# A change to a kernel

A Trainium2 kernel in raw Bass. Each change is traced through the code before it is run; then its result is given, and at the end why.

## The inputs

From the reference program:

~~~python
D_MODEL = 1024
BATCH = 1
SEQ = 256
DEPTH = 1
MLSTM_HEADS = 4
MLSTM_WIDTH = D_MODEL
MLSTM_HEAD_DIM = MLSTM_WIDTH // MLSTM_HEADS
MLSTM_CHUNK = 64
CONV_WIDTH = 4
ATTN_PATTERNS = ((128, 1), (512, 4), (2048, 16))
ATTN_GROUP_HEADS = 4
ATTN_HEAD_DIM = 128
ATTN_HEADS = ATTN_GROUP_HEADS * len(ATTN_PATTERNS)
ATTN_WIDTH = ATTN_HEADS * ATTN_HEAD_DIM
ATTN_OUT_WIDTH = ATTN_GROUP_HEADS * ATTN_HEAD_DIM
ATTN_BLOCK = 128
ALIBI_MAX_BIAS = 8.0
N_EXPERTS = 16
N_EXPERT_GROUPS = 4
EXPERTS_PER_GROUP = N_EXPERTS // N_EXPERT_GROUPS
TOP_K = 2
D_FF_EXPERT = 512
IN_SPLITS = (MLSTM_WIDTH, MLSTM_WIDTH, MLSTM_WIDTH, MLSTM_WIDTH, 2 * MLSTM_HEADS,
             ATTN_WIDTH, ATTN_WIDTH, ATTN_WIDTH, D_MODEL, D_MODEL)
IN_COLS = sum(IN_SPLITS)
EPS = 1e-6
kernel_name = "hybrid_mlstm_dilated_alibi_moe_block"
_drawn_inputs = setup_inputs
def setup_inputs(seed: int = 0) -> dict:
    key = jax.random.key(seed)
    ks = jax.random.split(key, 24)
    nrm = lambda k, shape, s: jax.random.normal(k, shape, jnp.float32) * s
    D, H = D_MODEL, MLSTM_HEADS
    i_b = nrm(ks[5], (DEPTH, H), 0.1)
    f_b = jnp.linspace(3.0, 6.0, H, dtype=jnp.float32)[None, :] + nrm(ks[6], (DEPTH, H), 0.1)
    return {
        "x": nrm(ks[0], (BATCH, SEQ, D), 1.0),
        "c": nrm(ks[1], (BATCH, D), 1.0),
        "ada_w": nrm(ks[2], (DEPTH, D, 6 * D), 0.5 * D ** -0.5),
        "ada_b": nrm(ks[3], (DEPTH, 6 * D), 0.02),
        "w_in": nrm(ks[4], (DEPTH, D, IN_COLS), D ** -0.5),
        "mlstm_conv": nrm(ks[7], (DEPTH, CONV_WIDTH, 2 * MLSTM_WIDTH), CONV_WIDTH ** -0.5),
        "mlstm_gate_b": jnp.concatenate([i_b, f_b], axis=-1),
        "mlstm_norm_g": 1.0 + nrm(ks[8], (DEPTH, MLSTM_WIDTH), 0.02),
        "w_branch_m": nrm(ks[9], (DEPTH, MLSTM_WIDTH, D), MLSTM_WIDTH ** -0.5),
        "w_branch_a": nrm(ks[10], (DEPTH, ATTN_OUT_WIDTH, D), ATTN_OUT_WIDTH ** -0.5),
        "w_out": nrm(ks[11], (DEPTH, D, D), D ** -0.5),
        "router_w": nrm(ks[12], (D, N_EXPERTS), D ** -0.5),
        "router_b": nrm(ks[13], (N_EXPERTS,), 0.01),
        "w_gate_e": nrm(ks[14], (DEPTH, N_EXPERTS, D, D_FF_EXPERT), D ** -0.5),
        "w_up_e": nrm(ks[15], (DEPTH, N_EXPERTS, D, D_FF_EXPERT), D ** -0.5),
        "w_down_e": nrm(ks[16], (DEPTH, N_EXPERTS, D_FF_EXPERT, D), D_FF_EXPERT ** -0.5),
        "norm_mix_g": 1.0 + nrm(ks[17], (DEPTH, D), 0.02),
        "norm_ffn_g": 1.0 + nrm(ks[18], (DEPTH, D), 0.02),
        "final_norm_g": 1.0 + nrm(ks[19], (D,), 0.02),
    }
def setup_inputs(seed=0):
    import zlib
    import numpy as np
    out = dict(_drawn_inputs(seed))
    spreads = {}
    factors = {'mlstm_norm_g': 8.0, 'norm_mix_g': 5.663, 'norm_ffn_g': 2.811, 'final_norm_g': 2.838}
    for name, (base, spread) in spreads.items():
        noise = np.random.default_rng([zlib.crc32(name.encode()), seed]).standard_normal(out[name].shape)
        drawn = base * np.exp(spread * noise) if base else spread * noise
        out[name] = __import__('jax').numpy.asarray(drawn.astype(out[name].dtype))
    for name, factor in factors.items():
        out[name] = (out[name] * factor).astype(out[name].dtype)
    return out
~~~

## The kernel

This version passes the check below. Parts that the changes do not touch are left out, as marked.

~~~python
import math
from contextlib import ExitStack
import concourse.bass as bass
from concourse import mybir
ALU = mybir.AluOpType
ACT = mybir.ActivationFunctionType
F32 = mybir.dt.float32
F32R = mybir.dt.float32r
I32 = mybir.dt.int32
AX_X = mybir.AxisListType.X
P = 128
D = 1024
KT = D // P
T = 256
TT = T // P
NB = 512
KB = 4
EPS = 1e-6
NEG = -1e30
MH, MD = 4, 256
AH, AD, AG = 12, 128, 3
AM = AH // AG
PATTERNS = ((128, 1), (512, 4), (2048, 16))
NE, FF = 16, 512
GROUPS, PER = 4, 4
SLOTS = 64
VISITS = T // SLOTS
RAW, RING = 4, 3
IF_AT = 4 * D
IF_N = 2 * MH
IN_GROUPS = (
# ... lines 32 to 40 left out
GROUP_LIST = IN_GROUPS + [("bm", 0, True), ("bm", NB, True), ("ba", 0, True), ("ba", NB, True),
                          ("wo", 0, False), ("wo", NB, False)]
EARLY = 3
BLOCKS = [(_g, _h * KB, _h == 0, _h == 1) for _h in range(2) for _g in range(EARLY)]
# ... lines 45 to 48 left out
LAST_BLOCK = {g: b for b, (g, _, _, end) in enumerate(BLOCKS) if end}
NBLK = len(BLOCKS)
BLK_IN = 2 * len(IN_GROUPS)
AHEAD = RING - 1
CONV_AT = {3: (0, 0), 4: (0, 1), 5: (1, 0), 6: (1, 1), 7: (2, 0), 8: (3, 0), 9: (3, 1), 10: (2, 1)}
WIF_AT = 6
GATES_AT, CUMSUM_AT, GATE_T_AT, GATE_BACK_AT = 9, 11, 12, 13
SCORE_M_AT = [14 + 2 * h for h in range(MH)]
VALUE_M_AT = [15 + 2 * h for h in range(MH)]
M_SCALE_AT = 22
MASKS_AT = 24
SCORE_A_AT = [28, 31, 34, 37]
TURN_A_AT = [30, 33, 36, 39]
VALUE_A_AT = [31, 34, 37, 40]
M_OUT_AT = 35
M_TURN_AT = [BLK_IN - 2, BLK_IN - 1]
FFN_COL_AT, SHIFT_LOGIT_AT = (42, 43), 44
BCAST_AT = {45: 0, 46: 3}
ADA_FIRST = 8
ADA_REST = 16
ADA_AT = {s: ADA_FIRST + i for i, s in enumerate([12, 13, 14, 15, 17, 18, 19, 21, 22, 23, 25, 26, 27, 30, 33, 36])}
FIRST = ([("ada", a) for a in range(4)] + [("w", 0), ("w", 1), ("ada", 4), ("ada", 5), ("w", 2), ("ada", 6), ("ada", 7),
                                           ("w", 3)])
STREAM = [item for item in FIRST if item[0] == "w"]
# ... lines 73 to 77 left out
POS = {item: n for n, item in enumerate(STREAM)}
QUADS = NE // 4
PAIRS = NE // 2
RSLOTS = 19
CHUNKS = 2 * PAIRS * 6
PARTS = [(matrix, half) for matrix in ("gate", "up", "down") for half in range(2)]
NPART = len(PARTS)
def build(nc, A, out):
    with ExitStack() as ctx:
        base = (nc.sbuf_base + 63) // 64 * 64
        ctx.enter_context(nc.sbuf_tensor("arena", [P, (nc.sbuf_usable_end - base) // 4 - 32], F32))
        K = 1024
        def at(name, kib, shape, dt=F32):
            return nc.alloc_sbuf_tensor_at(name, shape, dt, offset=base + int(kib * K))
        small_at = [192 * K]
        def small(name, shape, dt=F32):
            n = 4
            for s in shape[1:]:
                n *= s
            t = nc.alloc_sbuf_tensor_at(name, shape, dt, offset=base + small_at[0])
            small_at[0] += (n + 31) // 32 * 32
            assert base + small_at[0] <= nc.sbuf_usable_end - 256, (name, small_at[0])
            return t
        def sem(name):
            return ctx.enter_context(nc.semaphore(name))
# ... lines 103 to 132 left out
        ring = [at(f"ring{i}", k, [P, KB * FF]) for i, k in enumerate(
            [140, 148, 192, 96, 176, 80, 88] + last_raw[0:2] + [112, 104] + last_raw[2:4]
            + [32 + 8 * ((NBLK - 3) % RING), 56 + 8 * ((NBLK - 3) % RING), 32 + 8 * ((NBLK - 2) % RING),
               56 + 8 * ((NBLK - 2) % RING), 32 + 8 * ((NBLK - 1) % RING), 56 + 8 * ((NBLK - 1) % RING)])]
# ... lines 137 to 140 left out
        xg_hi = at("xg_hi", 120, [P, TT, D], F32R)
# ... lines 142 to 145 left out
        last_squares = at("last_squares", 138, [P, NB])
        y_hi_e = at("y_hi_e", 164, [P, D], F32R)
# ... lines 148 to 150 left out
        he_t = at("he_t", 172, [P, FF // P, 2 * SLOTS])
        scat = [at("scat0", 174, [P, T], F32R), at("scat1", 175, [P, T], F32R)]
        result = at("result", 120, [P, TT, D])
        fin_g = at("fin_g", 188, [P, D])
# ... lines 155 to 177 left out
        st = small("st", [P, 40])
# ... lines 179 to 191 left out
        many = small("many", [P, 2])
        many_i = small("many_i", [P, 2], I32)
        ps = [ctx.enter_context(nc.psum_tensor(f"ps{i}", [P, 512], F32)) for i in range(8)]
# ... lines 195 to 201 left out
        consts_ready, acc_zero = sem("consts_ready"), sem("acc_zero")
        pool_step, act_step, dve_step = sem("pool_step"), sem("act_step"), sem("dve_step")
        pe_side, act_side, dve_side = sem("pe_side"), sem("act_side"), sem("dve_side")
        qk_ready = sem("qk_ready")
        x_again, fin_loaded = sem("x_again"), sem("fin_loaded")
        ring_loaded = [sem(f"ring_loaded{i}") for i in range(RSLOTS)]
        chunk_used = sem("chunk_used")
        xg_split = sem("xg_split")
        onehot_ready, slots_turned, gathered, xe_act, xe_dve, scat_ready, scattered = (sem(n) for n in (
            "onehot_ready", "slots_turned", "gathered", "xe_act", "xe_dve", "scat_ready", "scattered"))
        sg_ready, he_ready, he_turned, he_t_ready, y_out, y_hi_ready, y_split = (sem(n) for n in (
            "sg_ready", "he_ready", "he_turned", "he_t_ready", "y_out", "y_hi_ready", "y_split"))
        moe_done, out_ready, stored = (sem(n) for n in ("moe_done", "out_ready", "stored"))
        order = {"pe": [], "act": [], "dve": []}
        def plan():
            pe, act, dve = order["pe"], order["act"], order["dve"]
            pe += ["vec_t", "x_t", "mod_col0"]
            act += ["c_silu", "x_ss", "x_sqrt", "x_norm", "x_up"] + [f"u_hi0_{k}" for k in range(KB)]
            dve += ["x_var", "x_rms", "vec", "chan0", "u_f32_0"] + [f"u_lo0_{k}" for k in range(KB)]
# ... lines 221 to 276 left out
                if s == LAST_BLOCK[25]:
                    dve += ["x1_0"]; act.append("x1_ss0")
                if s == LAST_BLOCK[25] + 1:
                    pe.append("x1_turn0"); act.append("x1_turned0")
            pe += ["wo_t0", "x1_turn1_t0", "x1_turn1_t1", "logits", "rank_sums"]
            act += ["x1_ss1_t0", "x1_turned1_t0", "x1_ss1_t1", "x1_turned1_t1", "x1_sqrt", "scores", "xg_hi0", "xg_hi1"]
            dve += ["x1_1_t0", "x1_1_t1", "x1_var", "x1_rms", "logits_all", "picked", "ranks", "many",
                    "x2_var0", "x2_var1"]
            act += ["x2_ss0", "x2_sqrt0", "x2_ss1", "x2_sqrt1"]
        plan()
        side_sem = {"pe": pe_side, "act": act_side, "dve": dve_side}
        where = {n: (e, i + 1) for e, names in order.items() for i, n in enumerate(names)}
        made = {"pe": 0, "act": 0, "dve": 0}
        def after(eng, *events):
            for e in events:
                engine, count = where[e]
                eng.wait_ge(side_sem[engine], count)
        def event(ins, name):
            engine, count = where[name]
            made[engine] += 1
            assert made[engine] == count, (name, made[engine], count)
            ins.then_inc(side_sem[engine], 1)
        def stepper(eng, s):
            count = [0]
            def step(ins):
                count[0] += 1
                ins.then_inc(s, 1)
                eng.wait_ge(s, count[0])
            return step
        conv_order = [g for g, half in CONV_AT.values() if half == 1]
        def evac_engine(g):
            return "dve" if GROUP_LIST[g][0] in ("qk", "bm", "ba", "wo") else "act"
        def banks_of(g):
            n = g if g < EARLY else (g - EARLY) % 2
            return 2 * n, 2 * n + 1
        def evacuated(eng, g):
            e = evac_engine(g)
            groups = [x for x in range(len(GROUP_LIST)) if evac_engine(x) == e]
            if e == "dve":
                groups = conv_order + groups[len(conv_order):]
            eng.wait_ge(evac_dve if e == "dve" else evac_act, groups.index(g) + 1)
        def raw_here(eng, item):
            n = POS[item]
            eng.wait_ge(raw_loaded[n % RAW], 16 * (n // RAW + 1))
            return raw[n % RAW]
        def used_up(eng, item):
            kind, n = item
            if kind == "w":
                eng.wait_ge(lo_ready, n + 1)
            else:
                eng.wait_ge(ada_done, n + 1)
        def block_source(item):
            kind, n = item
            if kind == "ada":
                h, k = (n - ADA_FIRST) // KT, (n - ADA_FIRST) % KT
                return A["ada_w"][0].rearrange("(p k) (a n) -> p k a n", k=KT, n=NB)[:, k, KB * (h + 1):KB * (h + 2), :]
            g, k0, _, _ = BLOCKS[n]
            name, c, _ = GROUP_LIST[g]
            w = {"bm": "w_branch_m", "ba": "w_branch_a", "wo": "w_out"}.get(name, "w_in")
            return A[w][0].rearrange("(k p) n -> p k n", p=P)[:, k0:k0 + KB, c:c + NB]
        def hm_bank(h, k):
            return ps[(0, 1, 4, 5)[2 * h + k // 2]][:, (k % 2) * T:(k % 2 + 1) * T]
# ... lines 339 to 341 left out
        def _(sp):
# ... lines 343 to 345 left out
            def load(slot, p, part, e):
                matrix, half = PARTS[part]
                w = matrices[matrix][(2 * p + e) % NE].rearrange("(k p) n -> p k n", p=P)
                k = w.shape[1] // 2
                sp.dma_start(ring[slot][:].rearrange("p (k n) -> p k n", k=k), w[:, half * k:(half + 1) * k, :]
                             ).then_inc(ring_loaded[slot], 16)
            def load_chunk(n):
                load(n % RSLOTS, n // (2 * NPART), n // 2 % NPART, n % 2)
# ... lines 354 to 394 left out
                    used_up(sp, ("w", NBLK - 13 + n))
                if n in (13, 15, 17):
                    sp.wait_ge(block_done, NBLK - 2 + (n - 13) // 2)
                load_chunk(n)
            after(sp, "logits")
            sp.dma_start(fin_g[:], A["final_norm_g"].rearrange("(a n) -> a n", a=1).broadcast_to([P, D])).then_inc(fin_loaded, 16)
            for n in range(RSLOTS, CHUNKS):
                sp.wait_ge(chunk_used, n - RSLOTS + 1)
                load_chunk(n)
            after(sp, "many")
            again = sp.value_load(many_i[0:1, 0:1], min_val=0, max_val=1)
            with sp.If(again == 1):
                with sp.Fori(0, VISITS - 1) as v:
                    for p in range(PAIRS):
                        sp.wait_ge(chunk_used, CHUNKS * v + (CHUNKS + 2 * p * NPART))
                        for part in range(NPART):
                            for e in range(2):
                                load(2 * part + e, p, part, e)
            for t in range(TT):
                for h in range(2):
                    sp.wait_ge(out_ready, 2 * t + h + 1)
                    sp.dma_start(out[0, t * P:(t + 1) * P, h * NB:(h + 1) * NB], result[:, t, h * NB:(h + 1) * NB]
                                 ).then_inc(stored, 16)
            sp.wait_ge(stored, 32 * TT)
        @block.gpsimd
        def _(pool):
            step = stepper(pool, pool_step)
            step(nc.gpsimd.memset(ones[:], 1.0))
            step(nc.gpsimd.memset(neg_tri[:], 0.0))
            nc.gpsimd.affine_select(out=ident[:], in_=neg_tri[:], compare_op=ALU.not_equal, fill=1.0, base=0,
                                    pattern=[[-1, P]], channel_multiplier=1).then_inc(consts_ready, 1)
            nc.gpsimd.affine_select(out=tri_le[:], in_=ones[:], compare_op=ALU.is_ge, fill=0.0, base=0,
                                    pattern=[[1, P]], channel_multiplier=-1).then_inc(consts_ready, 1)
            pool.wait_ge(consts_ready, 2)
            nc.gpsimd.affine_select(out=neg_tri[:], in_=neg_tri[:], compare_op=ALU.is_ge, fill=NEG, base=0,
                                    pattern=[[1, P]], channel_multiplier=-1).then_inc(consts_ready, 1)
            nc.gpsimd.iota(dist_i, pattern=[[-1, T]], base=P, channel_multiplier=1).then_inc(consts_ready, 1)
            nc.gpsimd.memset(mod[:], 0.0).then_inc(acc_zero, 1)
            after(pool, "a_prob3")
            nc.gpsimd.iota(slot_id, pattern=[[1, SLOTS]], base=0, channel_multiplier=0,
                           allow_small_or_imprecise_dtypes=True).then_inc(consts_ready, 1)
            nc.gpsimd.affine_select(out=tri_lt, in_=ones[:], compare_op=ALU.is_ge, fill=0.0, base=-1,
                                    pattern=[[1, P]], channel_multiplier=-1).then_inc(consts_ready, 1)
        @block.scalar
        def _(act):
            A_ = nc.scalar.activation
            step = stepper(act, act_step)
            def split_hi(b):
                src = raw_here(act, ("w", b))
                if b == 2:
                    act.wait_ge(ada_done, 5)
                if b >= RING:
                    act.wait_ge(block_done, b - RING + 1)
                nc.scalar.copy(hi[b % RING][:], src[:]).then_inc(hi_ready, 1)
# ... lines 449 to 473 left out
            def u_split_hi(j):
                after(act, "x_up", f"chan{j}")
                for k in range(KB * j, KB * (j + 1)):
                    ins = A_(u_hi[:, k, :], x_t[:, k, :], ACT.Identity, scale=chan[:, 2, k:k + 1], bias=chan[:, 0, k:k + 1])
                event(ins, f"u_hi{j}")
# ... lines 479 to 607 left out
            for t in range(TT):
                event(A_(xg_hi[:, t, :], x_res[:, t, :], ACT.Copy, scale=st[:, 14 + t:15 + t]), f"xg_hi{t}")
            def fill_xe(kb, cols, bank):
                for kk in (2 * kb, 2 * kb + 1):
                    ins = A_(xe_t[:, kk, 0:cols], ps[bank][:, (kk % 2) * T:(kk % 2) * T + cols], ACT.Identity,
                             scale=ffn_col[:, 1, kk:kk + 1], bias=ffn_col[:, 0, kk:kk + 1])
                ins.then_inc(xe_act, 1)
            def gate_silu(n):
                act.wait_ge(chunk_used, 2 * (n * NPART + 2))
                A_(sg[:], ps[4][:], ACT.Silu).then_inc(sg_ready, 1)
            def turn_out(n):
                act.wait_ge(he_turned, n + 1)
                nc.scalar.copy(he_t[:], ps[6][:].rearrange("p (k s) -> p k s", k=FF // P)).then_inc(he_t_ready, 1)
            def round_y(n):
                for h in range(2):
                    act.wait_ge(y_out, 2 * n + 1 + h)
                    nc.scalar.copy(y_hi_e[:, h * NB:(h + 1) * NB], y_e[:, h * NB:(h + 1) * NB]).then_inc(y_hi_ready, 1)
            for kb in (0, 2):
                act.wait_ge(gathered, kb + 1)
                fill_xe(kb, 4 * SLOTS, 4 + kb)
            for p in range(PAIRS):
                if p:
                    round_y(p - 1)
                gate_silu(p)
                turn_out(p)
                if p % 2 and p < PAIRS - 1:
                    for kb in (0, 2):
                        act.wait_ge(gathered, 4 * (p // 2 + 1) + kb + 1)
                        fill_xe(kb, 4 * SLOTS, 4)
            after(act, "many")
            again = act.value_load(many_i[0:1, 0:1], min_val=0, max_val=1)
            with act.If(again == 1):
                with act.Fori(0, (VISITS - 1) * PAIRS) as i:
                    for h in range(2):
                        act.wait_ge(y_out, 2 * i + (2 * PAIRS - 1 + h))
                        nc.scalar.copy(y_hi_e[:, h * NB:(h + 1) * NB], y_e[:, h * NB:(h + 1) * NB]).then_inc(y_hi_ready, 1)
                    for kb in (0, 2):
                        act.wait_ge(gathered, 4 * i + (4 * QUADS + kb + 1))
                        fill_xe(kb, 2 * SLOTS, 7)
                    act.wait_ge(chunk_used, 2 * NPART * i + (CHUNKS + 4))
                    A_(sg[:], ps[4][:], ACT.Silu).then_inc(sg_ready, 1)
                    act.wait_ge(he_turned, i + (PAIRS + 1))
                    nc.scalar.copy(he_t[:], ps[6][:].rearrange("p (k s) -> p k s", k=FF // P)).then_inc(he_t_ready, 1)
                round_y(VISITS * PAIRS - 1)
            with act.If(again == 0):
                round_y(PAIRS - 1)
            A_(st[:, 31:32], st[:, 2:3], ACT.Sqrt)
            for t in range(TT):
                for h in range(2):
                    act.wait_ge(moe_done, 2 * h + t + 1)
                    ins = A_(last_squares[:], ps[2 * t + h][:], ACT.Square, scale=1.0 / 32.0,
                             accum_out=st[:, 16 + 2 * t + h:17 + 2 * t + h])
                    if h == 0:
                        step(ins)
                event(ins, f"x2_ss{t}")
                after(act, f"x2_var{t}")
                event(A_(st[:, 32 + t:33 + t], st[:, 20 + t:21 + t], ACT.Sqrt), f"x2_sqrt{t}")
        @block.vector
        def _(dve):
            V = nc.vector
            step = stepper(dve, dve_step)
            ramp = rt[:, 15, 0, :]
            def split_lo(b):
                dve.wait_ge(hi_ready, b + 1)
                if b == 2:
                    dve.wait_ge(ada_done, 6)
                src = raw[POS[("w", b)] % RAW]
                V.tensor_tensor(lo[b % RING][:], src[:], hi[b % RING][:].bitcast(F32), ALU.subtract
                                ).then_inc(lo_ready, 1)
# ... lines 677 to 703 left out
            def inv_rms(ss, var, name):
                event(V.tensor_scalar(var, ss, 1.0 / D, EPS, ALU.mult, ALU.add), name)
# ... lines 706 to 709 left out
            after(dve, "c_silu")
            def modulate(j, bank):
                after(dve, "vec", f"mod_col{j}")
                half = slice(KB * j, KB * (j + 1))
                step(V.tensor_tensor(chan[:, 0:2, half], ps[bank][:, 0:2 * KT].rearrange("p (a k) -> p a k", a=2)[:, :, half],
                                     vec[:, 80:96].rearrange("p (a k) -> p a k", a=2)[:, :, half], ALU.add))
                event(V.scalar_tensor_tensor(out=chan[:, 2, half], in0=chan[:, 1, half], scalar=1.0,
                                             in1=vec[:, 64 + KB * j:68 + KB * j], op0=ALU.add, op1=ALU.mult), f"chan{j}")
                after(dve, "x_up", f"chan{j}")
                for k in range(KB * j, KB * (j + 1)):
                    ins = V.tensor_scalar(u_f32[:, k, :], x_t[:, k, :], chan[:, 2, k:k + 1], chan[:, 0, k:k + 1],
                                          ALU.mult, ALU.add)
                event(ins, f"u_f32_{j}")
            def split_first():
                after(dve, "u_f32_0")
                for k in range(KB):
                    after(dve, f"u_hi0_{k}")
                    event(V.tensor_tensor(u_lo[:, k, :], u_f32[:, k, :], u_hi[:, k, :].bitcast(F32), ALU.subtract), f"u_lo0_{k}")
            def u_split_lo(j):
                after(dve, f"u_f32_{j}", f"u_hi{j}")
                half = slice(KB * j, KB * (j + 1))
                event(V.tensor_tensor(u_lo[:, half, :], u_f32[:, half, :], u_hi[:, half, :].bitcast(F32), ALU.subtract),
                      f"u_lo{j}")
# ... lines 733 to 967 left out
            def one_hot_first(src3, best, key, dst3, width, pick=ALU.is_equal):
                step(V.tensor_reduce(best, src3, AX_X, ALU.max))
                for t in range(TT):
                    ins = V.scalar_tensor_tensor(out=key[:, t, :], in0=src3[:, t, :], scalar=best[:, t:t + 1],
                                                 in1=ramp[:, 0:width], op0=ALU.is_equal, op1=ALU.mult)
                step(ins)
                step(V.tensor_reduce(best, key, AX_X, ALU.max))
                step(V.tensor_tensor(dst3, key, best.unsqueeze(2).broadcast_to([P, TT, width]), pick))
# ... lines 976 to 987 left out
            event(V.tensor_tensor(rt[:, PICK], rt[:, OH1], rt[:, OH2], ALU.add), "picked")
# ... lines 989 to 1005 left out
            def build_onehot(q):
                for t in range(TT):
                    ins = V.tensor_tensor(
                        onehot[:, t, :].rearrange("p (e s) -> p e s", e=4),
                        slot_id.unsqueeze(1).broadcast_to([P, 4, SLOTS]),
                        slot_tab[:, t, 4 * q:4 * q + 4].unsqueeze(2).broadcast_to([P, 4, SLOTS]), ALU.is_equal)
                ins.then_inc(onehot_ready, 1)
            def fill_xe(kb, cols, bank):
                for kk in (2 * kb, 2 * kb + 1):
                    ins = V.tensor_scalar(xe_t[:, kk, 0:cols], ps[bank][:, (kk % 2) * T:(kk % 2) * T + cols],
                                          ffn_col[:, 1, kk:kk + 1], ffn_col[:, 0, kk:kk + 1], ALU.mult, ALU.add)
                ins.then_inc(xe_dve, 1)
            def gate_y():
                for h in range(2):
                    ins = V.tensor_tensor(y_e[:, h * NB:(h + 1) * NB], ps[6 + h][:], mod[:, 3, h * NB:(h + 1) * NB], ALU.mult)
                    ins.then_inc(y_out, 1)
            def split_y(h):
                cols = slice(h * NB, (h + 1) * NB)
                V.tensor_tensor(y_lo_e[:, cols], y_e[:, cols], y_hi_e[:, cols].bitcast(F32), ALU.subtract).then_inc(y_split, 1)
            def take_slots(side):
                V.tensor_copy(scat[side][:], ps[7][:, 0:T])
                for s in range(2):
                    rows_s = slice(64 * s, 64 * s + 64)
                    ins = V.tensor_copy(w_slot[rows_s, side:side + 1], ps[7][rows_s, T + s:T + s + 1])
                ins.then_inc(scat_ready, 1)
            def weigh(side):
                V.scalar_tensor_tensor(out=he[:], in0=ps[5][:], scalar=w_slot[:, side:side + 1], in1=sg[:],
                                       op0=ALU.mult, op1=ALU.mult).then_inc(he_ready, 1)
            dve.wait_ge(consts_ready, 6)
            build_onehot(0)
            for t in range(TT):
                after(dve, f"xg_hi{t}")
                V.scalar_tensor_tensor(out=xg_lo[:, t, :], in0=x_res[:, t, :], scalar=st[:, 14 + t:15 + t],
                                       in1=xg_hi[:, t, :].bitcast(F32), op0=ALU.mult, op1=ALU.subtract).then_inc(xg_split, 1)
            event(V.tensor_scalar(many_i[:, 0:1], many[:, 0:1], float(SLOTS), None, ALU.is_gt), "many")
            for kb in (1, 3):
                dve.wait_ge(gathered, kb + 1)
                fill_xe(kb, 4 * SLOTS, 4 + kb)
            for p in range(PAIRS):
                if p:
                    dve.wait_ge(chunk_used, 2 * p * NPART)
                    gate_y()
                    for h in range(2):
# ... lines 1049 to 1055 left out
                dve.wait_ge(sg_ready, p + 1)
                dve.wait_ge(chunk_used, 2 * (p * NPART + 4))
                weigh(p % 2)
                if p % 2 and p < PAIRS - 1:
                    for kb in (1, 3):
                        dve.wait_ge(gathered, 4 * (p // 2 + 1) + kb + 1)
                        fill_xe(kb, 4 * SLOTS, 5)
            dve.wait_ge(chunk_used, CHUNKS)
            gate_y()
            after(dve, "many")
            again = dve.value_load(many_i[0:1, 0:1], min_val=0, max_val=1)
            for h in range(2):
                dve.wait_ge(y_hi_ready, 2 * PAIRS - 1 + h)
                split_y(h)
            with dve.If(again == 1):
                with dve.Fori(0, (VISITS - 1) * PAIRS) as i:
                    V.tensor_copy(w_pair[:], comb_tab[:, :, bass.ds(2 * i + NE, 2)])
                    for t in range(TT):
                        for s in range(2):
# ... lines 1075 to 1080 left out
                    dve.wait_ge(scattered, i + 1)
                    dve.wait_ge(slots_turned, i + (PAIRS + 1))
                    take_slots(1)
                    dve.wait_ge(scat_ready, i + (PAIRS + 1))
                    dve.wait_ge(sg_ready, i + (PAIRS + 1))
                    dve.wait_ge(chunk_used, 2 * NPART * i + (CHUNKS + 8))
                    weigh(1)
                    dve.wait_ge(chunk_used, 2 * NPART * i + (CHUNKS + 2 * NPART))
                    gate_y()
                    for h in range(2):
                        dve.wait_ge(y_hi_ready, 2 * i + (2 * PAIRS + 1 + h))
                        split_y(h)
            dve.wait_ge(fin_loaded, 16)
            for t in range(TT):
                after(dve, f"x2_ss{t}")
                event(V.tensor_scalar(st[:, 20 + t:21 + t], st[:, 16 + 2 * t:17 + 2 * t], st[:, 17 + 2 * t:18 + 2 * t], EPS,
                                      ALU.add, ALU.add), f"x2_var{t}")
                after(dve, f"x2_sqrt{t}")
                step(V.reciprocal(st[:, 34 + t:35 + t], st[:, 32 + t:33 + t]))
                for h in range(2):
                    ins = V.scalar_tensor_tensor(out=result[:, t, h * NB:(h + 1) * NB], in0=ps[2 * t + h][:],
                                                 scalar=st[:, 34 + t:35 + t], in1=fin_g[:, h * NB:(h + 1) * NB],
                                                 op0=ALU.mult, op1=ALU.mult)
                    ins.then_inc(out_ready, 1)
        @block.tensor
        def _(pe):
            mm, tr = nc.tensor.matmul, nc.tensor.transpose
            pe.wait_ge(consts_ready, 2)
            def mod_columns(j, bank):
                pe.wait_ge(ada_done, 4 * (j + 1))
                for m in range(2):
                    for c in range(KB):
                        n = KT * m + KB * j + c
                        ins = mm(ps[bank][:, n:n + 1], acc_a[:, m, (KB * j + c) * P:(KB * j + c + 1) * P], ones[:, 0:1],
                                 start=(m == 0 and c == 0), stop=True, skip_group_check=True)
                event(ins, f"mod_col{j}")
# ... lines 1117 to 1127 left out
            def logits(t, h):
                for k in range(KB):
                    ins = mm(ps[4][:, t * NE:(t + 1) * NE], x_res_t[h][:, k, t * P:(t + 1) * P], rw_scaled[:, KB * h + k, :],
                             start=(t == 0 and h == 0 and k == 0), stop=(h == 1 and k == KB - 1), skip_group_check=True)
                return ins
# ... lines 1133 to 1325 left out
            def start_sums(t, h):
                mm(ps[2 * t + h][:], ident[:], x_res[:, t, h * NB:(h + 1) * NB], start=True, stop=False, skip_group_check=True)
            evacuated(pe, 26)
            for t in range(TT):
                for h in range(2):
                    start_sums(t, h)
            def keep_busy(n):
                for _ in range(n):
                    mm(ps[7][:], xg_hi[:, 0, 0:P], xg_hi[:, 0, 0:NB], start=True, stop=True)
            after(pe, "xg_hi0")
            keep_busy(8)
            after(pe, "logits_all", "picked")
            pe.wait_ge(consts_ready, 6)
            pick = rt[:, 9]
            mm(ps[4][:, 0:TT * NE], tri_lt, pick, start=True, stop=False, skip_group_check=True)
            mm(ps[4][:, NE:3 * NE], ones[:], pick[:, 0, :].unsqueeze(1).broadcast_to([P, TT, NE]), start=False, stop=False,
               skip_group_check=True)
            event(mm(ps[4][:, TT * NE:(TT + 1) * NE], ones[:], pick[:, 1, :], start=False, stop=True, skip_group_check=True),
                  "rank_sums")
            def gather_part(kb, cols, bank, parts=(0, 1)):
                for kk in (2 * kb, 2 * kb + 1):
                    dst = ps[bank][:, (kk % 2) * T:(kk % 2) * T + cols]
                    for part in parts:
                        x = (xg_hi, xg_lo)[part]
                        for t in range(TT):
                            ins = mm(dst, x[:, t, kk * P:(kk + 1) * P], onehot[:, t, 0:cols],
                                     start=(part == 0 and kk % 2 == 0 and t == 0), stop=(part == 1 and t == TT - 1),
                                     skip_group_check=True)
                if parts[-1] == 1:
                    ins.then_inc(gathered, 1)
            def gate_or_up(bank, half, slots, col):
                for k in range(KB):
                    kk = KB * half + k
                    for s in range(2):
                        w = ring[slots[s]][:].rearrange("p (k n) -> p k n", k=KB)
                        ins = mm(ps[bank][64 * s:64 * s + 64, :], xe_t[:, kk, col + s * SLOTS:col + (s + 1) * SLOTS], w[:, k, :],
                                 start=(kk == 0), stop=(kk == KT - 1))
                        if k == KB - 1:
                            ins.then_inc(chunk_used, 1)
            def down(half, slots):
                for h in range(2):
                    for k in range(2):
                        kk = 2 * half + k
                        for s in range(2):
                            w = ring[slots[s]][:].rearrange("p (k n) -> p k n", k=2)
                            ins = mm(ps[6 + h][64 * s:64 * s + 64, :], he_t[:, kk, s * SLOTS:(s + 1) * SLOTS],
                                     w[:, k, h * NB:(h + 1) * NB], start=(kk == 0), stop=(kk == FF // P - 1))
                            if k == 1 and h == 1:
                                ins.then_inc(chunk_used, 1)
            def turn_slots(col, weights):
                for t in range(TT):
                    tr(ps[7][:, t * P:(t + 1) * P], onehot[:, t, col:col + 2 * SLOTS].bitcast(F32), ident[:])
                for t in range(TT):
                    ins = mm(ps[7][:, T:T + 2], onehot[:, t, col:col + 2 * SLOTS].bitcast(F32), weights[:, t, :],
                             start=(t == 0), stop=(t == TT - 1))
                ins.then_inc(slots_turned, 1)
            def turn_he():
                for k in range(FF // P):
                    ins = tr(ps[6][:, k * P:(k + 1) * P], he[:, k * P:(k + 1) * P], ident[:])
                ins.then_inc(he_turned, 1)
            def scatter(side, t, halves=(0, 1)):
                for h in halves:
                    for y in (y_hi_e, y_lo_e):
                        ins = mm(ps[2 * t + h][:], scat[side][:, t * P:(t + 1) * P], y[:, h * NB:(h + 1) * NB],
                                 start=False, stop=False, skip_group_check=True)
                return ins
            def group_slots(g):
                slots = [(2 * g + e) % RSLOTS for e in range(2)]
                for e in range(2):
                    pe.wait_ge(ring_loaded[slots[e]], 16 * ((2 * g + e) // RSLOTS + 1))
                return slots
            keep_busy(3)
# ... lines 1398 to 1404 left out
            for p in range(PAIRS):
                col = (p % 2) * 2 * SLOTS
                for half in range(2):
                    if p % 2 == 0:
                        pe.wait_ge(xe_act, 2 * (p // 2) + (half + 1 if p == 0 else 2))
                        pe.wait_ge(xe_dve, 2 * (p // 2) + (half + 1 if p == 0 else 2))
                    else:
                        pe.wait_ge(sg_ready, p)
# ... lines 1413 to 1433 left out
                    pe.wait_ge(xe_act, 2 * q + 1)
                    gather_part(2, 4 * SLOTS, 4)
                    pe.wait_ge(xe_dve, 2 * q + 1)
                    gather_part(3, 4 * SLOTS, 5)
                pe.wait_ge(scat_ready, p + 1)
                pe.wait_ge(he_t_ready, p + 1)
                for half in range(2):
                    down(half, group_slots(p * NPART + 4 + half))
            after(pe, "many")
            again = pe.value_load(many_i[0:1, 0:1], min_val=0, max_val=1)
            with pe.If(again == 1):
                with pe.Fori(0, (VISITS - 1) * PAIRS) as i:
                    pe.wait_ge(y_split, 2 * i + 2 * PAIRS)
                    pe.wait_ge(scat_ready, i + PAIRS)
                    scatter(1, 0)
                    scatter(1, 1).then_inc(scattered, 1)
                    pe.wait_ge(onehot_ready, i + (QUADS + 1))
                    for kb in range(4):
                        if kb > 1:
                            pe.wait_ge(xe_act if kb == 2 else xe_dve, 2 * i + (2 * QUADS + 1))
                        gather_part(kb, 2 * SLOTS, 5 if kb % 2 else 7)
                    pe.wait_ge(xe_act, 2 * i + (2 * QUADS + 2))
                    pe.wait_ge(xe_dve, 2 * i + (2 * QUADS + 2))
                    for e in range(2 * NPART):
                        pe.wait_ge(ring_loaded[e], 16 * i + 16 * ((CHUNKS - 1 - e) // RSLOTS + 2))
                    for half in range(2):
                        gate_or_up(4, half, (2 * half, 2 * half + 1), 0)
                    turn_slots(0, w_pair)
                    for half in range(2):
                        gate_or_up(5, half, (4 + 2 * half, 5 + 2 * half), 0)
                    pe.wait_ge(he_ready, i + (PAIRS + 1))
                    turn_he()
                    pe.wait_ge(scat_ready, i + (PAIRS + 1))
                    pe.wait_ge(he_t_ready, i + (PAIRS + 1))
                    for half in range(2):
                        down(half, (8 + 2 * half, 9 + 2 * half))
                pe.wait_ge(y_split, 2 * VISITS * PAIRS)
            for h in range(2):
                pe.wait_ge(y_split, 2 * PAIRS - 1 + h)
                for t in range(TT):
                    scatter(1, t, (h,)).then_inc(moe_done, 1)
_INS = ["x", "c", "ada_w", "ada_b", "w_in", "mlstm_conv", "mlstm_gate_b", "mlstm_norm_g", "w_branch_m", "w_branch_a",
        "w_out", "router_w", "router_b", "w_gate_e", "w_up_e", "w_down_e", "norm_mix_g", "norm_ffn_g", "final_norm_g"]
_OUTS = [((1, 256, 1024), "float32")]
def kernel(**inputs):
    import numpy as _np
    import concourse.bacc as _bacc
    from concourse import mybir as _mybir
# ... lines 1482 to 1484 left out
    for name in _INS:
        a = _np.ascontiguousarray(inputs[name])
        arrays[f"in_{name}_dram"] = a
        aps[name] = nc.dram_tensor(f"in_{name}_dram", a.shape, _mybir.dt.from_np(a.dtype), kind="ExternalInput").ap()
    shape, dtype = _OUTS[0]
    out = nc.dram_tensor("out_0_dram", shape, _mybir.dt.from_np(_np.dtype(dtype)), kind="ExternalOutput").ap()
# ... lines 1491 to 1494 left out
~~~

## The check

Each version is built for the chip and then run in the instruction-level simulator with its race detector on. The run must end, and the outputs must be finite and agree with the reference within bounds. A version can fail by a data race, a semaphore race, a deadlock, NaN or inf, wrong values, a read of memory that it has not written, or a refusal by the build. The simulator fills memory that was never written with NaN and refuses most reads of bytes that still belong to an earlier tile.

## Change 1, to the kernel above

~~~diff
--- before.py
+++ after.py
@@ -205,13 +205,14 @@
         qk_ready = sem("qk_ready")
         x_again, fin_loaded = sem("x_again"), sem("fin_loaded")
         ring_loaded = [sem(f"ring_loaded{i}") for i in range(RSLOTS)]
+        last_loaded = [sem(f"last_loaded{e}") for e in range(2)]
         chunk_used = sem("chunk_used")
         xg_split = sem("xg_split")
         onehot_ready, slots_turned, gathered, xe_act, xe_dve, scat_ready, scattered = (sem(n) for n in (
             "onehot_ready", "slots_turned", "gathered", "xe_act", "xe_dve", "scat_ready", "scattered"))
         sg_ready, he_ready, he_turned, he_t_ready, y_out, y_hi_ready, y_split = (sem(n) for n in (
             "sg_ready", "he_ready", "he_turned", "he_t_ready", "y_out", "y_hi_ready", "y_split"))
-        moe_done, out_ready, stored = (sem(n) for n in ("moe_done", "out_ready", "stored"))
+        moe_done, out_act, out_dve, stored = (sem(n) for n in ("moe_done", "out_act", "out_dve", "stored"))
         order = {"pe": [], "act": [], "dve": []}
         def plan():
             pe, act, dve = order["pe"], order["act"], order["dve"]
@@ -281,7 +282,7 @@
             pe += ["wo_t0", "x1_turn1_t0", "x1_turn1_t1", "logits", "rank_sums"]
             act += ["x1_ss1_t0", "x1_turned1_t0", "x1_ss1_t1", "x1_turned1_t1", "x1_sqrt", "scores", "xg_hi0", "xg_hi1"]
             dve += ["x1_1_t0", "x1_1_t1", "x1_var", "x1_rms", "logits_all", "picked", "ranks", "many",
-                    "x2_var0", "x2_var1"]
+                    "x2_g0", "x2_g1", "x2_var0", "x2_rms0", "x2_var1", "x2_rms1"]
             act += ["x2_ss0", "x2_sqrt0", "x2_ss1", "x2_sqrt1"]
         plan()
         side_sem = {"pe": pe_side, "act": act_side, "dve": dve_side}
@@ -398,9 +399,25 @@
                 load_chunk(n)
             after(sp, "logits")
             sp.dma_start(fin_g[:], A["final_norm_g"].rearrange("(a n) -> a n", a=1).broadcast_to([P, D])).then_inc(fin_loaded, 16)
-            for n in range(RSLOTS, CHUNKS):
+            for n in range(RSLOTS, CHUNKS - 4):
                 sp.wait_ge(chunk_used, n - RSLOTS + 1)
                 load_chunk(n)
+            def load_columns(slot, e, h, q_of, done):
+                w = matrices["down"][NE - 2 + e].rearrange("(k p) n -> p k n", p=P)
+                for q in q_of:
+                    sp.dma_start(ring[slot][:].rearrange("p (k n) -> p k n", k=KB)[:, 2 * q:2 * q + 2, :],
+                                 w[:, 2 * q:2 * q + 2, h * NB:(h + 1) * NB]).then_inc(done, 16)
+            for e in range(2):
+                n = CHUNKS - 4 + e
+                sp.wait_ge(chunk_used, n - RSLOTS + 1)
+                w = matrices["down"][NE - 2 + e].rearrange("(k p) n -> p k n", p=P)
+                sp.dma_start(ring[n % RSLOTS][:].rearrange("p (k n) -> p k n", k=KB), w[:, :, 0:NB]
+                             ).then_inc(ring_loaded[n % RSLOTS], 16)
+            for q in range(2):
+                for e in range(2):
+                    n = CHUNKS - 2 + e
+                    sp.wait_ge(chunk_used, n - RSLOTS + 1)
+                    load_columns(n % RSLOTS, e, 1, (q,), last_loaded[e] if q else ring_loaded[n % RSLOTS])
             after(sp, "many")
             again = sp.value_load(many_i[0:1, 0:1], min_val=0, max_val=1)
             with sp.If(again == 1):
@@ -412,7 +429,7 @@
                                 load(2 * part + e, p, part, e)
             for t in range(TT):
                 for h in range(2):
-                    sp.wait_ge(out_ready, 2 * t + h + 1)
+                    sp.wait_ge(out_dve if h else out_act, t + 1)
                     sp.dma_start(out[0, t * P:(t + 1) * P, h * NB:(h + 1) * NB], result[:, t, h * NB:(h + 1) * NB]
                                  ).then_inc(stored, 16)
             sp.wait_ge(stored, 32 * TT)
@@ -634,6 +651,7 @@
                     for kb in (0, 2):
                         act.wait_ge(gathered, 4 * (p // 2 + 1) + kb + 1)
                         fill_xe(kb, 4 * SLOTS, 4)
+            A_(st[:, 31:32], st[:, 2:3], ACT.Sqrt)
             after(act, "many")
             again = act.value_load(many_i[0:1, 0:1], min_val=0, max_val=1)
             with act.If(again == 1):
@@ -651,7 +669,6 @@
                 round_y(VISITS * PAIRS - 1)
             with act.If(again == 0):
                 round_y(PAIRS - 1)
-            A_(st[:, 31:32], st[:, 2:3], ACT.Sqrt)
             for t in range(TT):
                 for h in range(2):
                     act.wait_ge(moe_done, 2 * h + t + 1)
@@ -662,6 +679,9 @@
                 event(ins, f"x2_ss{t}")
                 after(act, f"x2_var{t}")
                 event(A_(st[:, 32 + t:33 + t], st[:, 20 + t:21 + t], ACT.Sqrt), f"x2_sqrt{t}")
+            for t in range(TT):
+                after(act, f"x2_g{t}", f"x2_rms{t}")
+                A_(result[:, t, 0:NB], result[:, t, 0:NB], ACT.Copy, scale=st[:, 34 + t:35 + t]).then_inc(out_act, 1)
         @block.vector
         def _(dve):
             V = nc.vector
@@ -1015,8 +1035,8 @@
                     ins = V.tensor_scalar(xe_t[:, kk, 0:cols], ps[bank][:, (kk % 2) * T:(kk % 2) * T + cols],
                                           ffn_col[:, 1, kk:kk + 1], ffn_col[:, 0, kk:kk + 1], ALU.mult, ALU.add)
                 ins.then_inc(xe_dve, 1)
-            def gate_y():
-                for h in range(2):
+            def gate_y(halves=(0, 1)):
+                for h in halves:
                     ins = V.tensor_tensor(y_e[:, h * NB:(h + 1) * NB], ps[6 + h][:], mod[:, 3, h * NB:(h + 1) * NB], ALU.mult)
                     ins.then_inc(y_out, 1)
             def split_y(h):
@@ -1060,11 +1080,11 @@
                     for kb in (1, 3):
                         dve.wait_ge(gathered, 4 * (p // 2 + 1) + kb + 1)
                         fill_xe(kb, 4 * SLOTS, 5)
-            dve.wait_ge(chunk_used, CHUNKS)
-            gate_y()
             after(dve, "many")
             again = dve.value_load(many_i[0:1, 0:1], min_val=0, max_val=1)
             for h in range(2):
+                dve.wait_ge(chunk_used, CHUNKS - 2 + 2 * h)
+                gate_y((h,))
                 dve.wait_ge(y_hi_ready, 2 * PAIRS - 1 + h)
                 split_y(h)
             with dve.If(again == 1):
@@ -1092,16 +1112,17 @@
                         split_y(h)
             dve.wait_ge(fin_loaded, 16)
             for t in range(TT):
+                dve.wait_ge(moe_done, t + 1)
+                event(V.tensor_tensor(result[:, t, 0:NB], ps[2 * t][:], fin_g[:, 0:NB], ALU.mult), f"x2_g{t}")
+            for t in range(TT):
                 after(dve, f"x2_ss{t}")
                 event(V.tensor_scalar(st[:, 20 + t:21 + t], st[:, 16 + 2 * t:17 + 2 * t], st[:, 17 + 2 * t:18 + 2 * t], EPS,
                                       ALU.add, ALU.add), f"x2_var{t}")
                 after(dve, f"x2_sqrt{t}")
-                step(V.reciprocal(st[:, 34 + t:35 + t], st[:, 32 + t:33 + t]))
-                for h in range(2):
-                    ins = V.scalar_tensor_tensor(out=result[:, t, h * NB:(h + 1) * NB], in0=ps[2 * t + h][:],
-                                                 scalar=st[:, 34 + t:35 + t], in1=fin_g[:, h * NB:(h + 1) * NB],
-                                                 op0=ALU.mult, op1=ALU.mult)
-                    ins.then_inc(out_ready, 1)
+                event(V.reciprocal(st[:, 34 + t:35 + t], st[:, 32 + t:33 + t]), f"x2_rms{t}")
+                after(dve, f"x2_rms{t}")
+                V.scalar_tensor_tensor(out=result[:, t, NB:D], in0=ps[2 * t + 1][:], scalar=st[:, 34 + t:35 + t],
+                                       in1=fin_g[:, NB:D], op0=ALU.mult, op1=ALU.mult).then_inc(out_dve, 1)
         @block.tensor
         def _(pe):
             mm, tr = nc.tensor.matmul, nc.tensor.transpose
@@ -1329,9 +1350,9 @@
             for t in range(TT):
                 for h in range(2):
                     start_sums(t, h)
-            def keep_busy(n):
+            def keep_busy(n, bank=7):
                 for _ in range(n):
-                    mm(ps[7][:], xg_hi[:, 0, 0:P], xg_hi[:, 0, 0:NB], start=True, stop=True)
+                    mm(ps[bank][:], xg_hi[:, 0, 0:P], xg_hi[:, 0, 0:NB], start=True, stop=True)
             after(pe, "xg_hi0")
             keep_busy(8)
             after(pe, "logits_all", "picked")
@@ -1372,6 +1393,14 @@
                                      w[:, k, h * NB:(h + 1) * NB], start=(kk == 0), stop=(kk == FF // P - 1))
                             if k == 1 and h == 1:
                                 ins.then_inc(chunk_used, 1)
+            def last_down(h, kk_of, slots):
+                for kk in kk_of:
+                    for s in range(2):
+                        w = ring[slots[s]][:].rearrange("p (k n) -> p k n", k=KB)
+                        ins = mm(ps[6 + h][64 * s:64 * s + 64, :], he_t[:, kk, s * SLOTS:(s + 1) * SLOTS], w[:, kk, :],
+                                 start=(kk == 0), stop=(kk == KB - 1))
+                        if kk == KB - 1:
+                            ins.then_inc(chunk_used, 1)
             def turn_slots(col, weights):
                 for t in range(TT):
                     tr(ps[7][:, t * P:(t + 1) * P], onehot[:, t, col:col + 2 * SLOTS].bitcast(F32), ident[:])
@@ -1437,8 +1466,16 @@
                     gather_part(3, 4 * SLOTS, 5)
                 pe.wait_ge(scat_ready, p + 1)
                 pe.wait_ge(he_t_ready, p + 1)
-                for half in range(2):
-                    down(half, group_slots(p * NPART + 4 + half))
+                if p < PAIRS - 1:
+                    for half in range(2):
+                        down(half, group_slots(p * NPART + 4 + half))
+                else:
+                    last_down(0, range(KB), group_slots(p * NPART + 4))
+                    slots = group_slots(p * NPART + 5)
+                    last_down(1, (0, 1), slots)
+                    for e in range(2):
+                        pe.wait_ge(last_loaded[e], 16)
+                    last_down(1, (2, 3), slots)
             after(pe, "many")
             again = pe.value_load(many_i[0:1, 0:1], min_val=0, max_val=1)
             with pe.If(again == 1):
@@ -1472,6 +1509,8 @@
                 pe.wait_ge(y_split, 2 * PAIRS - 1 + h)
                 for t in range(TT):
                     scatter(1, t, (h,)).then_inc(moe_done, 1)
+                if h == 0:
+                    keep_busy(4, 4)
 _INS = ["x", "c", "ada_w", "ada_b", "w_in", "mlstm_conv", "mlstm_gate_b", "mlstm_norm_g", "w_branch_m", "w_branch_a",
         "w_out", "router_w", "router_b", "w_gate_e", "w_up_e", "w_down_e", "norm_mix_g", "norm_ffn_g", "final_norm_g"]
 _OUTS = [((1, 256, 1024), "float32")]
~~~

### Trace

1. The diff, hunk by hunk.
- Semaphores: adds `last_loaded[0..1]`; `out_ready` becomes `out_act` and `out_dve`.
- Plan: the dve list gains `x2_g0`, `x2_g1`, `x2_rms0`, `x2_rms1`.
- Sync queue: ordinary loads stop at chunk 91. Chunks 92 and 93 become the column half 0:512 of down for experts 14 and 15; 94 and 95 become columns 512:1024, each in two DMAs.
- Stores wait on `out_act` (h=0) or `out_dve` (h=1).
- ScalarE: the dummy Sqrt into `st[:, 31:32]` moves earlier; a final in-place scaling of `result[:, t, 0:NB]` is added.
- VectorE: `gate_y` takes halves; the last one is split by half; `x2_g` writes `result[:, t, 0:NB]` from `ps[2 * t]`; the reciprocal becomes an event.
- TensorE: `keep_busy` takes a bank; `last_down` is new; the last pair uses it; `keep_busy(4, 4)` goes between the h=0 and h=1 final scatters.

2. Load counts. CHUNKS = 2·8·6 = 96. Chunk 92: 92//2 = 46, 46%6 = 4, p = 7, so it is a down chunk of expert 14, as `NE - 2 + e` says. Slots are 92→16, 93→17, 94→18, 95→0. `group_slots` wants 16·(94//19+1) = 80 on slot 18, which has loads 18, 37, 56, 75, 94 = 5·16. Slot 0 wants 96, with loads 0, 19, 38, 57, 76, 95 = 6·16. Only the q=0 DMA goes to `ring_loaded`; q=1 goes to `last_loaded[e]`, which rises 0→16 and is awaited at 16. Each semaphore has one DMA of this phase, so no partial count can mix. Reuse waits are `n - RSLOTS + 1`: 74, 75, 76, 77, the same as the old loop. The repeat body expects 16·((95−0)//19+2) = 112 on slot 0, which is 96 plus one load. The counts agree.

3. Shapes of the new loads. `w` is [128, 4, 1024]; `w[:, :, 0:512]` is [128, 4, 512], and the slot viewed with k=4 is [128, 4, 512]. The q pieces are [128, 2, 512] on both sides. `last_down` reads `w[:, kk, :]` with h fixing the columns, against `he_t[:, kk, ...]`; that is the same kk as `2 * half + k` in `down`. The values are right.

4. Does `chunk_used` still count 96, and does `gate_y` read complete banks? `last_down(0, ...)` increments at kk=3 for s=0 and s=1, reaching 94. `last_down(1, (0, 1))` adds none, and `(2, 3)` reaches 96. VectorE waits `CHUNKS - 2 + 2 * h`: 94 before ps[6], 96 before ps[7]. The Trainium skill's TensorE page says matmuls start and complete in program order, so 94 means both partition halves of ps[6] are done. While VectorE reads ps[6], TensorE writes ps[7], another bank. The ps[7] readers in `take_slots` are behind `pe.wait_ge(scat_ready, p + 1)`, and ScalarE's read of ps[6] is behind `he_t_ready`. This closes.

5. Does the split at the end deadlock? VectorE: y_out 15, waits y_hi_ready 15. ScalarE `round_y(7)` h=0 waits y_out 2·7+1 = 15, gives y_hi_ready 15. Then y_out 16 follows chunk_used 96, and ScalarE waits 16. In the repeat branch the first trip waits 2·0+15+h, the same. TensorE reaches 96 with loads only. No cycle. Placement of the pair-6 scatter is in omitted lines, and that part is left aside.

6. Event order. VectorE issues g0, g1, var0, rms0, var1, rms1, as the plan lists them. ScalarE issues ss0, sqrt0, ss1, sqrt1. g0 and g1 wait for moe_done 1 and 2 and for none of these ScalarE events. The final scaling waits `x2_g{t}` and `x2_rms{t}`, and the store of h=0 waits `out_act` t+1. The second half needs moe_done 3 and 4 through `x2_ss`. Nothing hangs, and each half is multiplied by fin_g and by the reciprocal once.

7. `keep_busy(4, 4)` and bank 4. The last reader of ps[4] is `gate_silu(7)`, or in the repeat branch the loop's Silu; `weigh` waits sg_ready, and `turn_he` on TensorE comes after he_ready. The write of ps[4] is ordered behind that read. The bank is free.

8. What does `keep_busy(4, 4)` read? `mm(ps[bank][:], xg_hi[:, 0, 0:P], xg_hi[:, 0, 0:NB], ...)`. `xg_hi` is at 120 KiB, [P, 2, 1024] of 4 bytes, so 120 to 128 KiB. `result = at("result", 120, [P, TT, D])` is at the same 120 KiB. `xg_hi[:, 0, 0:NB]` is bytes 120 to 122 KiB, exactly `result[:, 0, 0:NB]`.

9. Who writes those bytes, and behind what? The new line `dve.wait_ge(moe_done, t + 1)` with t=0 passes at 1, then `V.tensor_tensor(result[:, t, 0:NB], ps[2 * t][:], ...)` writes them. TensorE's order is scatter(1, 0, (0,)) → moe_done 1, scatter(1, 1, (0,)) → moe_done 2, four `keep_busy` matmuls with no increment, then wait y_split 16 and the h=1 scatters → 3 and 4. moe_done 1 precedes the `keep_busy` reads, so it proves nothing about them.

10. Could some other wait order it? VectorE between y_split 15 and the write waits chunk_used 96, y_hi_ready 16, fin_loaded 16 and moe_done 1, and in the repeat branch also the loop's waits. The first comes from `last_down`, before `keep_busy`; y_hi_ready comes from ScalarE, which itself waits y_out from VectorE. None follows `keep_busy`. In the old code the first write of `result` came after `x2_ss0`, behind moe_done 3, which TensorE issues later than any such read; the move to moe_done 1 loses that. So a VectorE write and TensorE reads of the same SBUF bytes are unordered, in either branch of `again`. The dummy product in ps[4] is never read, so values would not show it.

11. A second place: ps[0]. ScalarE's Square for t=0, h=0 waits moe_done 1 and reads ps[0]; VectorE's `x2_g0` waits moe_done 1 and reads ps[0]. The same holds for ps[2] at t=1, at moe_done 2. No edge separates the two engines. The Trainium skill's PSUM page says two engines on one bank and quadrant at once collide, reads against reads included. Previously VectorE's reads came after `x2_ss{t}`, hence after ScalarE's.

12. Remaining places. The early Sqrt touches only `st` columns 31 and 2. `step` is no longer called for the reciprocal, but `after(dve, f"x2_rms{t}")` replaces its wait. The in-place Copy on ScalarE covers columns 0:512 while VectorE writes 512:1024, which are disjoint.

13. Weighing. Arithmetic, counts and progress all hold. Two orderings are missing: `result[:, 0, 0:NB]` written over `xg_hi` while `keep_busy(4, 4)` may still read it, and ps[0]/ps[2] read by two engines on the same moe_done value. Both are of one kind. The forecast is a data race, the `xg_hi`/`result` overlap being the firmest and the shared bank reads next.

Verdict before the run: it fails with a data race (chance of passing: 4 in 100).

### Result

The version failed with a data race.

~~~text
PsumBankConflict: PSUM bank conflict (core 0): DVE READ(ps0) and the earlier Activation READ(ps0) both use PSUM bank 0, partitions 0-31, and nothing orders them: the earlier instruction is Activation instruction #268 and engine DVE is only synchronized with Activation instructions through #267.
Prior Instruction I-1245 : ACT Activation wait:S[moe_done]>=1 out=[dt.float32@last_squares_121_set:[[512, 128], [1, 512]], dt.float32@st_146_set+16:[[40, 128], [1, 1]]] in=[dt.float32@ps0_set:[[512, 128], [1, 512]], 0, 0.03125, 0] func=ActivationFunctionType.Square  update:S[act_step]++1
Current Instruction I-2172 : DVE TensorTensor wait:S[moe_done]>=1 out=[dt.float32@result_129_set:[[2048, 128], [1, 512]]] in=[dt.float32@ps0_set:[[512, 128], [1, 512]], dt.float32@fin_g_130_set:[[1024, 128], [1, 512]]] op=AluOpType.mult  update:S[dve_side]++1
~~~

## Trying a fix

Step 11 found it: DVE's TensorTensor is `x2_g0`, ACT's Activation #268 is the Square of ps0; both wait `moe_done>=1`, and DVE has synchronized only through #267. ACT must wait for `x2_g{t}`, since the opposite wait deadlocks at t=1. Steps 8 to 10's `xg_hi` race needs other operands.

~~~diff
--- before.py
+++ after.py
@@ -673,4 +673,6 @@
                 for h in range(2):
                     act.wait_ge(moe_done, 2 * h + t + 1)
+                    if h == 0:
+                        after(act, f"x2_g{t}")
                     ins = A_(last_squares[:], ps[2 * t + h][:], ACT.Square, scale=1.0 / 32.0,
                              accum_out=st[:, 16 + 2 * t + h:17 + 2 * t + h])
@@ -1511,5 +1513,6 @@
                     scatter(1, t, (h,)).then_inc(moe_done, 1)
                 if h == 0:
-                    keep_busy(4, 4)
+                    for _ in range(4):
+                        mm(ps[4][:], scat[1][:, 0:P], y_hi_e[:, 0:NB], start=True, stop=True)
 _INS = ["x", "c", "ada_w", "ada_b", "w_in", "mlstm_conv", "mlstm_gate_b", "mlstm_norm_g", "w_branch_m", "w_branch_a",
         "w_out", "router_w", "router_b", "w_gate_e", "w_up_e", "w_down_e", "norm_mix_g", "norm_ffn_g", "final_norm_g"]
~~~

Both products precede `x2_var0` on VectorE and need no Square, so ScalarE's new waits close ps0 and ps2 without a cycle. The fillers read `scat[1]` and `y_hi_e`, which the scatter just used and nothing printed writes afterwards, so `result` no longer overlaps them. No count changes. The remaining risk is the earlier `y_out` at `chunk_used` 94, whose safety likely rests on pair 6's scatter in left-out lines. Chance of passing: 88 in 100.

The patched version passed the check.

The pass confirms both hunks together; the filler hunk was not tested alone, and no chip ran the patched version. The patch cures the fault, giving up the overlap of ps0's Square with `x2_g0`. The forecast's "close ps0 and ps2" is too wide: ps2 was already ordered, so the t=1 wait adds nothing. "ACT must wait" is too strong: at t=0 alone VectorE could have waited for the Square. Pair 6's scatter remains a guess at left-out lines.

## Why change 1 failed

The rule comes from the message and from the Trainium skill's PSUM page: two engines on one bank and quadrant must be ordered, reads against reads included. Before the change VectorE read ps0 only behind `after(dve, f"x2_ss{t}")`, hence after both Squares of that t.

On a chip. A chip can be harmed: the skill page reports ScalarE-read with VectorE-read raising PSUM_COLLISION on 20 of 20 executes measured, mostly with wrong data for the readers. This kernel on a chip is not run.

The trace in hindsight. Step 11 decided it, naming the ps0 pair that the message reports.

Step 11 is false in "The same holds for ps[2] at t=1": ScalarE reaches that Square only after `after(act, "x2_var0")`, and VectorE issues `x2_g1` before `x2_var0` on the same counted semaphore, so that read was ordered. Step 13 repeats it in "ps[0]/ps[2] read by two engines on the same moe_done value"; of these two banks only ps[0] was unordered.

Step 13 put the `xg_hi`/`result` overlap first; the message names ps0. That overlap stands in the failing code by steps 8 to 10 but was not reported. The patched version lacks it: its filler matmuls read `scat[1]` and `y_hi_e`.

Step 5 set aside pair-6 scatter placement, in left-out lines.

To carry over. When a PSUM read is moved earlier onto the producer's semaphore, list every other engine that reads or writes the same bank and quadrant and check that an edge orders it with the moved read, since two reads also need an edge. Before calling a second bank unordered, follow the later waits on a counted semaphore back through the other engine's queue.
